# A change to a kernel

A Trainium2 kernel in raw Bass. Each change is traced through the code before it is run; then its result is given, and at the end why.

## The inputs

From the reference program:

~~~python
D_MODEL = 1024
BATCH = 1
SEQ = 256
DEPTH = 1
HEAD_DIM = 64
A_HEADS = 4
B_HEADS = 4
C_HEADS = 8
C_KV_HEADS = 2
A_W = A_HEADS * HEAD_DIM
B_W = B_HEADS * HEAD_DIM
C_QW = C_HEADS * HEAD_DIM
C_KVW = C_KV_HEADS * HEAD_DIM
N_BRANCH = 3
IN_SIZES = (A_W, A_W, A_W, B_W, B_W, B_W, B_HEADS, C_QW, C_KVW, C_KVW, D_MODEL, D_MODEL, D_MODEL)
IN_COLS = sum(IN_SIZES)
MOBA_BLOCK = 256
MOBA_TOPK = 3
Q_BLOCK = 128
WINDOW = 128
NUM_BUCKETS = 32
MAX_DISTANCE = 4096
D_FF = 2816
CONV_WIDTH = 3
EPS = 1e-6
NEG = -1e30
SCALE = HEAD_DIM ** -0.5
MEM_LEN = 256
D_MIX = D_MODEL
D_RWKV = D_MIX // 2
D_CONV = D_MIX - D_RWKV
RWKV_HEAD = 64
RWKV_HEADS = D_RWKV // RWKV_HEAD
CONV_WIDTH_2 = 31
DECAY_LORA = 64
AAA_LORA = 64
MV_LORA = 32
GATE_LORA = 128
XA_HEADS = 4
XA_HEAD_DIM = D_MODEL // XA_HEADS
D_FF_2 = -(-8 * D_MODEL // (3 * 256)) * 256
RMS_EPS = 1e-6
LN_EPS = 1e-5
GN_EPS = 64e-5
DECAY_SCALE = math.exp(-0.5)
N_RWKV_COLS = 3 * D_RWKV + DECAY_LORA + AAA_LORA + GATE_LORA
def setup_inputs(seed=0):
    out = dict(first_inputs(seed))
    for name, value in second_inputs(seed + 1).items():
        if name != "x":
            out[name + "_2"] = value
    return out
def setup_inputs(seed=0):
    import zlib
    import numpy as np
    out = dict(_drawn_inputs(seed))
    spreads = {}
    factors = {'sinks': 3.041, 'conv_b': 2.691, 'conv_ln_b_2': 4.463, 'k_k_2': 7.708, 'lnx_b_2': 5.841}
    for name, (base, spread) in spreads.items():
        noise = np.random.default_rng([zlib.crc32(name.encode()), seed]).standard_normal(out[name].shape)
        drawn = base * np.exp(spread * noise) if base else spread * noise
        out[name] = __import__('jax').numpy.asarray(drawn.astype(out[name].dtype))
    for name, factor in factors.items():
        out[name] = (out[name] * factor).astype(out[name].dtype)
    return out
~~~

## The kernel

This version passes the check below. Parts that the changes do not touch are left out, as marked.

~~~python
import math
from contextlib import ExitStack
import numpy as np
import concourse.bass as bass
from concourse import mybir
F32 = mybir.dt.float32
F32R = mybir.dt.float32r
ALU = mybir.AluOpType
ACT = mybir.ActivationFunctionType
AX = mybir.AxisListType
P = 128
T = 256
TT = T // P
D = 1024
KD = D // P
HD = 64
# ... lines 17 to 24 left out
CHUNK = 64
CHUNKS = T // CHUNK
TAPS = 31
NUM_BUCKETS = 32
BIAS_ROW = 384
RAW = 4
# ... lines 31 to 33 left out
STAGE_SLABS = (("qkv", 9), ("gates", 12), ("proj", 4), ("w_o", 4), ("up", 22), ("down", 11),
# ... lines 35 to 43 left out
FIRST_UNIT, _n = {}, 0
for _name, _count in STAGE_UNITS:
    FIRST_UNIT[_name] = _n
    _n += _count
UNIT_SIGNAL, _others = {}, 0
for _name, _count in STAGE_UNITS:
    for _i in range(_count):
# ... lines 51 to 54 left out
        if _slab is None:
            _others += 1
            UNIT_SIGNAL[FIRST_UNIT[_name] + _i] = ("out_ready", _others)
        else:
            UNIT_SIGNAL[FIRST_UNIT[_name] + _i] = ("slab_used", FIRST_SLAB[_name] + _slab + 1)
VEC_PARTS = (("ln1", 8), ("ln2", 8), ("g0", 8), ("g2", 8), ("g4", 8), ("mem_g", 8), ("mu", 14),
             ("tap", TAPS * 4), ("conv_b", 4), ("ln_g", 4), ("ln_b", 4), ("w0", 4), ("a0", 4),
             ("k_k", 4), ("k_a", 4), ("r_k", 4), ("lnx_g", 4), ("lnx_b", 4))
VEC, _n = {}, 0
for _name, _count in VEC_PARTS:
    VEC[_name] = _n
    _n += _count
VECS = _n
FILL = {"ln1": 0, "merged": 1, "ln2": 2, "g0": 3, "mem": 4, "mixed": 5, "g2": 6, "xa": 7, "g4": 8}
TRANSPOSED = ("ln1", "ln2", "g0", "mem", "g2", "g4")
STATS = {"ln1": 0, "ln2": 1, "ln_f": 2, "g0": 3, "mem": 4, "y1": 5, "g2": 6, "y3": 7, "g4": 8, "y5": 9}
# ... lines 71 to 76 stand in the diff
              ("incl_st", CHUNK), ("ident_st", CHUNK), ("scan", T), ("eps", 1), ("ln_eps", 1), ("gn_eps", 1),
              ("level0_t", CHUNK), *((f"level{i}", CHUNK) for i in range(LEVELS)),
              ("causal", 384), ("cum", 2 * P), ("turn", P))
# ... lines 80 to 84 left out
LATE_PARTS = (("ident32", 32), ("heads", 32), ("center", P), ("spread", 4 * P))
LATE_AT = _n = MASKS["causal"][0]
for _name, _count in LATE_PARTS:
# ... lines 88 to 94 stand in the diff
            *((f"{step}{c}", 4) for c in range(CHUNKS) for step in ("r", "u", "s")),
            ("gc", 10), ("gv", 128))
MEM_DONE, _n = {}, 0
# ... lines 98 to 101 left out
HEAD_GROUPS = (("A", 0), ("B", 4), ("C", 8), ("C", 12))
SEMAPHORES = (
# ... lines 104 to 107 left out
    "dve_step",
    "fb_split", "bias_ps_ready", "bias_row_ready", "z_ready", "e_ready",
    "log1p_ready", "neglog_ready", "cum_ready", "scores_ready", "scores_freed",
# ... lines 111 to 117 stand in the diff
    "feat_ready", "tok_ready", "tok_evac", "prod1_ready", "prod1_evac", "pvec_in", "fb_hi", "bonus_evac", "vb_ready",
    "z_mm", "l_mm", "z_st_ready", "tz_mm", "t_mm", "t_ready", "tt_ready",
    "mv_ready", "mv_evac", "r_mm", "r_evac", "u_mm", "u_evac", "s_mm", "s_ready", "y_mm", "y2_mm", "y2_evac", "ysum_ready",
# ... lines 121 to 126 left out
class Steps:
    def __init__(self, engine, semaphore):
        self.engine, self.semaphore, self.count, self.turn, self.per_turn = engine, semaphore, 0, None, 0
    def do(self, instruction):
        instruction.then_inc(self.semaphore, 1)
        self.count += 1
    def settle(self):
        if self.turn is None:
            self.engine.wait_ge(self.semaphore, self.count)
        else:
            self.engine.wait_ge(self.semaphore, self.turn * self.per_turn + self.count)
def build(nc, x_in, mem_in, weights, fb_w, pairs_vec, vec_in, rows_in, masks_in, late_in, onehot_in, table_in,
          row_small, lora_in, bias_scratch, out):
    with ExitStack() as ctx:
        def sb(name, shape, dt=F32, where=ctx):
            return where.enter_context(nc.sbuf_tensor(name, shape, dt))
        sems = {name: ctx.enter_context(nc.semaphore(name)) for name in SEMAPHORES}
        raw_in = [ctx.enter_context(nc.semaphore(f"raw_in_{s}")) for s in range(RAW)]
        out_freed = [sems["out_freed_0"], sems["out_freed_1"]]
        ps = ctx.enter_context(nc.psum_tensor("ps", [P, 8, 512], F32))
# ... lines 147 to 155 left out
        vec = sb("vec", [P, VECS])
# ... lines 157 to 162 left out
        def m(name):
            at, width = MASKS[name]
            return masks[:, at:at + width]
# ... lines 166 to 190 left out
        rw = sb("rw", [P, 12, 4 * T], F32, rwkv)
        glu = sb("glu", [P, 4, TAPS - 1 + T], F32, rwkv)
        cacc = sb("cacc", [P, 4, T], F32, rwkv)
        tok = sb("tok", [P, 3, TT, 512], F32, rwkv)
# ... lines 195 to 197 left out
        state = sb("state", [P, 2, 4, HD], F32, rwkv)
# ... lines 199 to 207 left out
        def mixed_tiles(i):
            if i == IN2["lora"]:
                return (wa[:, 0, :], 12), (wa[:, 1, :], 13)
            for name, mu in (("k", 4), ("r", 0), ("v", 8)):
                if i in IN2[name]:
                    t = 2 * IN2[name].index(i)
                    return (rt(name, t), mu + t), (rt(name, t + 1), mu + t + 1)
        lora_w = row_gain[:, :].rearrange("p (a n) -> p a n", a=2)
        SLOT = {"k": 0, "beta": 1, "a": 2, "P": 3, "w": 4, "Pinv": 5, "Pprev": 6, "tmp": 7, "r": 8,
                "kk": 9, "v": 10, "g": 11}
        def rwide(name):
            return rw[:, SLOT[name], :]
# ... lines 220 to 223 left out
        ru = rwide("Pprev").rearrange("p (a n) -> p a n", a=2)
        mv = rwide("Pinv").rearrange("p (a n) -> p a n", a=TT)
        LT = rwide("w").rearrange("p (u n) -> p u n", u=16)
        Z_st = glu[:, :, :].rearrange("p a n -> p (a n)")[:, 0:1024].rearrange("p (u n) -> p u n", u=16)
# ... lines 228 to 237 stand in the diff
        def banks(b, count):
            return ps[:, b:b + count, :].rearrange("p a n -> p (a n)")
        ident, ones_head, ones_all = m("ident"), m("ones_head"), m("ones_all")
        block = ctx.enter_context(nc.Block())
        @block.sync
        def _(sp):
# ... lines 244 to 252 left out
            with sp.Fori(0, turns) as turn:
                for s in range(RAW):
                    sp.wait_ge(sems["lo_ready"], turn * RAW + (s + 1))
                    src = weights[bass.ds(turn * RAW + (RAW + s), 1)].rearrange("a p n -> (a p) n")
                    sp.dma_start(raw[:, s, :], src).then_inc(raw_in[s], 16)
# ... lines 258 to 265 left out
        def _(pool):
            pool.dma_start(vec[:, :], vec_in).then_inc(sems["consts_in"], 16)
            for src, dst in ((fb_w, fbw[:, :]), (onehot_in, onehot[:, :, :]), (table_in, table[:, :]),
                             (row_small.partition_broadcast(P), small[:, :])):
                pool.dma_start(dst, src).then_inc(sems["small_in"], 16)
            def load_row_gain(n, free_after):
                if free_after:
# ... lines 273 to 278 stand in the diff
            pool.wait_ge(sems["bias_rows_out"], 32)
            for first, place, width in ((0, P, P), (P, 0, 2 * P)):
                src = bass.AP(bias_scratch.tensor, place, [[1, P], [BIAS_ROW, 12], [1, width]])
                pool.dma_start(bias[:, :, first:first + width], src).then_inc(sems["bias_in"], 16)
            pool.wait_ge(sems["x_ready"], X_READY["w_o"] + TT)
            pool.dma_start(pvec[:, :, :], pairs_vec).then_inc(sems["pvec_in"], 16)
# ... lines 285 to 291 stand in the diff
                    .then_inc(sems["taps_ready"], 1)
            pool.wait_ge(sems["x_ready"], X_READY["ln_f"] + TT)
            pool.dma_start(lora_w[:, :, :], lora_in).then_inc(sems["lora_in"], 16)
# ... lines 295 to 301 stand in the diff
                pool.wait_ge(sems["hi_ready"], n + 1)
                nc.gpsimd.tensor_tensor(w_lo[:, n % SPLIT, :], raw[:, n % RAW, :], w_hi[:, n % SPLIT, :].bitcast(F32),
                                        ALU.subtract).then_inc(sems["lo_ready"], 1)
# ... lines 305 to 307 left out
        def _(act):
            A = nc.scalar.activation
# ... lines 310 to 320 left out
            def sumsq(name, src, waits=None):
# ... lines 322 to 334 left out
            def fill_normed(name):
                z, col = TRANSPOSED.index(name), VEC["mem_g" if name == "mem" else name]
                for k in range(KD):
                    act.wait_ge(sems["xt_ready"], 4 * z + k // 2 + 1)
                    A(hT_hi[:, k, :], ps[:, transposed_bank(name, k), k % 2 * T:k % 2 * T + T], ACT.Copy,
                      scale=vec[:, col + k:col + k + 1]).then_inc(sems["hT_hi_ready"], 1)
            def unit(u, turn=0):
                signal, count = UNIT_SIGNAL[u]
                act.wait_ge(sems[signal], count + 4 * turn)
                return bank(u % 2)
            def evacuated(u, instruction):
                instruction.then_inc(out_freed[u % 2], 1)
            def wait_unit(u):
                act.wait_ge(out_freed[u % 2], u // 2 + 1)
# ... lines 349 to 361 left out
            for i, (dst, s) in enumerate(((0, scale), (2, 1.0), ("v", 0), (4, scale), (6, 1.0), ("v", 256),
                                          (8, scale), (10, scale), ("kv", 512))):
                splits(n0 + i + 1)
                src = unit(u0 + i).rearrange("p (a n) -> p a n", a=2)
# ... lines 366 to 377 left out
            def exps(g):
                act.wait_ge(sems["negmax_ready"], g + 1)
                for i in range(4):
                    for qt in range(TT):
                        s, e = (0, P) if qt == 0 else (P, 3 * P)
                        col = qt * 16 + 4 * g + i
                        A(sc[:, g % 2, i, s:e], sc[:, g % 2, i, s:e], ACT.Exp, bias=ast[:, 88 + col:89 + col],
                          accum_out=ast[:, 120 + col:121 + col]).then_inc(sems["probs_ready"], 1)
# ... lines 386 to 421 left out
            def up_pair(p, turn=0):
                n, u = FIRST_SLAB["up"] + 2 * p, FIRST_UNIT["up"] + 2 * p
                for s in range(2):
                    src = unit(u + s, turn)
                    if s == 0 and p >= 2:
                        act.wait_ge(sems["g_lo_ready"], p - 1 + 2 * turn)
                    for c in range(2):
                        col = 4 * (2 * s + c)
# ... lines 430 to 435 left out
                act.wait_ge(out_freed[u % 2], u // 2 + 1 + 2 * turn)
# ... lines 437 to 449 left out
            def mix_base(u, tiles):
                src = unit(u)
# ... lines 452 to 468 stand in the diff
                for t in range(4):
                    A(rt(name, t), banks(2 + 2 * j, 2)[:, t * T:(t + 1) * T], ACT.Sigmoid,
                      bias=vec[:, VEC[vec_name] + t:VEC[vec_name] + t + 1]).then_inc(sems["logw_ready"], 1)
            n0, u0 = FIRST_SLAB["in2"], FIRST_UNIT["in2"]
            for i in range(11):
                splits(n0 + i + 1)
                if i in IN2["gate"]:
                    half = IN2["gate"].index(i)
                    evacuated(u0 + i, A(rwide("tmp")[:, half * 512:half * 512 + 512], unit(u0 + i), ACT.Sigmoid))
                elif i not in IN2["value"]:
# ... lines 479 to 483 left out
                elif i == 2:
                    act.wait_ge(sems["mem_in"], 32)
                    sumsq("mem", lambda t: xn[:, t, :])
                elif i == 3:
                    lora_sigmoid(0, "w", "w0")
# ... lines 489 to 500 stand in the diff
                    A(rwide("Pprev"), rwide("Pprev"), ACT.Exp, scale=-DECAY_SCALE).then_inc(sems["decay_ready"], 1)
                    act.wait_ge(sems["decay_ready"], 1)
                    A(rwide("P"), rwide("P"), ACT.Exp, scale=-DECAY_SCALE).then_inc(sems["decay_ready"], 1)
# ... lines 504 to 512 stand in the diff
            to_token_rows(1, 1, 6)
            act.wait_ge(sems["cmean_used"], 1)
            A(csq.rearrange("p t n -> p (t n)"), cacc[:, :, :].rearrange("p a n -> p (a n)"), ACT.Square)\
                .then_inc(sems["csq_ready"], 1)
            n_m, u_m, n_o = FIRST_SLAB["mem"], FIRST_UNIT["mem"], FIRST_SLAB["out2"]
# ... lines 518 to 524 left out
            for t in range(4):
                A(rt("g", t), rt("g", t), ACT.Copy, scale=vec[:, VEC["lnx_g"] + t:VEC["lnx_g"] + t + 1])\
                    .then_inc(sems["gain_ready"], 1)
            act.wait_ge(sems["cn_ready"], 1)
            for t in range(4):
                A(cacc[:, t, :], cacc[:, t, :], ACT.Silu, bias=vec[:, VEC["ln_b"] + t:VEC["ln_b"] + t + 1],
                  scale=vec[:, VEC["ln_g"] + t:VEC["ln_g"] + t + 1]).then_inc(sems["csilu_ready"], 1)
            memory_units = [0]
            def memory_until(point):
                while memory_units[0] < MEM_DONE[point]:
                    i = memory_units[0]
                    if i < 4:
                        dst, src = kmT[:, 2 * i:2 * i + 2, :].rearrange("p a n -> p (a n)"), unit(u_m + i)
                    else:
                        dst = vm[:, :, (i - 4) * T:(i - 3) * T]
                        src = unit(u_m + i).rearrange("p (t n) -> p t n", t=TT)
# ... lines 541 to 557 left out
            for half in range(2):
                A(rwide("tmp")[:, half * 512:half * 512 + 512], bank(2 + half), ACT.Square).then_inc(sems["gsq_ready"], 1)
# ... lines 560 to 568 left out
            for t in range(4):
                A(hT_hi[:, t, :], cacc[:, t, :], ACT.Copy).then_inc(sems["hT_hi_ready"], 1)
# ... lines 571 to 582 left out
            def cross_exps(h):
                act.wait_ge(sems["xnegmax"], h + 1)
                for qt in range(TT):
                    col = 2 * h + qt
                    A(xs[:, h, qt, :], ps[:, 2 + h % 2, qt * T:(qt + 1) * T], ACT.Exp, bias=cst[:, 8 + col:9 + col],
                      accum_out=cst[:, 16 + col:17 + col]).then_inc(sems["xprobs"], 1)
# ... lines 589 to 609 left out
            def gu_pair(p, turn=0):
                n, u = FIRST_SLAB["gu2"] + 2 * p, FIRST_UNIT["gu2"] + 2 * p
                split(n + 1, turn)
                src = unit(u, turn)
                if p >= 2:
                    act.wait_ge(sems["g_lo_ready"], PAIRS + p - 1 + 2 * turn)
                A(ub[:, p % 2, 0, :, :].rearrange("p a n -> p (a n)"), src, ACT.Silu).then_inc(out_freed[u % 2], 1)
# ... lines 617 to 619 left out
            def gu_high(p, turn=0):
                u = FIRST_UNIT["gu2"] + 2 * p + 1
                act.wait_ge(out_freed[u % 2], u // 2 + 1 + 2 * turn)
# ... lines 623 to 633 left out
        def _(dve):
            V = nc.vector
            step = Steps(dve, sems["dve_step"])
# ... lines 637 to 645 left out
            def do(instruction):
                step.do(instruction)
            def settle():
                step.settle()
            def unit(u, turn=0):
                signal, count = UNIT_SIGNAL[u]
                dve.wait_ge(sems[signal], count + 4 * turn)
                return bank(u % 2)
            def evacuated(u, instruction):
                instruction.then_inc(out_freed[u % 2], 1)
            def wait_unit(u, turn=0):
                dve.wait_ge(out_freed[u % 2], u // 2 + 1 + 2 * turn)
# ... lines 658 to 668 left out
            def fill_normed(name, tiles=range(KD)):
                z, col = FILL[name], VEC["mem_g" if name == "mem" else name]
# ... lines 671 to 692 left out
            src = unit(u0 + 9)
# ... lines 694 to 701 left out
            V.tensor_scalar(ast[:, 16:24], ast[:, 16:24], 1.0, None, ALU.add).then_inc(sems["z_ready"], 1)
# ... lines 703 to 707 left out
            V.tensor_copy(neglog_wide[:, :, :, :], ast[:, 40:48].rearrange("p (t h) -> p t h", t=TT)
                          .unsqueeze(3).broadcast_to([P, TT, 4, P])).then_inc(sems["neglog_ready"], 1)
# ... lines 710 to 712 left out
            def maxima(g):
                kind, _ = HEAD_GROUPS[g]
                if g >= 2:
                    dve.wait_ge(sems["pT_ready"], 4 * (g - 1))
                for i in range(4):
                    h = 4 * g + i
                    dve.wait_ge(sems["scores_ready"], h + 1)
                    dst = sc[:, g % 2, i, :]
                    if kind == "B":
                        V.scalar_tensor_tensor(out=dst[:, 0:P], in0=ps[:, 2 + h % 2, 0:P], scalar=ast[:, 48 + i:49 + i],
                                               in1=m("causal")[:, 0:P], op0=ALU.add, op1=ALU.add)
                        V.scalar_tensor_tensor(out=dst[:, P:384], in0=ps[:, 2 + h % 2, P:384],
                                               scalar=ast[:, 52 + i:53 + i], in1=m("causal")[:, P:384],
                                               op0=ALU.add, op1=ALU.add).then_inc(sems["scores_freed"], 1)
# ... lines 727 to 777 left out
            wait_unit(FIRST_UNIT["gates"] + 11)
            wait_unit(FIRST_UNIT["gates"] + 10)
            for j in range(12):
                splits(n0 + (j // 4 + 1 if j < 8 else 3 + (j - 8) // 2) )
                branch, q = j // 4, j % 4
                gate = sig[:, 8 * branch + 2 * q:8 * branch + 2 * q + 2, :].rearrange("p a n -> p (a n)")
# ... lines 784 to 800 left out
            def add_acc(name):
                for t in range(TT):
# ... lines 803 to 806 left out
                    V.tensor_tensor(x[:, t, :], x[:, t, :], banks(4 + 2 * t, 2), ALU.add).then_inc(sems["x_ready"], 1)
# ... lines 808 to 816 left out
            def up_pair(p, turn=0):
                n, u = FIRST_SLAB["up"] + 2 * p, FIRST_UNIT["up"] + 2 * p
                for s in range(2):
                    src = unit(u + s, turn)
                    dve.wait_ge(sems["base_ready"], 4 * p + 2 * s + 2 + 8 * turn)
                    for tap in (1, 0):
                        lag = 2 - tap
                        for c in range(2):
                            dst = ub[:, p % 2, s, c, lag:T]
# ... lines 826 to 845 left out
            with dve.Fori(0, (PAIRS - 1) // 2) as turn:
                step.turn = turn
                up_pair(1, turn)
                up_pair(2, turn)
            step.turn = None
            step.count += step.per_turn * ((PAIRS - 1) // 2 - 1)
# ... lines 852 to 857 left out
                V.scalar_tensor_tensor(out=x[:, t, :], in0=x[:, t, :], scalar=inverse_rms("ln_f", t),
                                       in1=row_gain[:, :], op0=ALU.mult, op1=ALU.mult).then_inc(sems["x_ready"], 1)
            do(V.memset(glu[:, :, 0:TAPS - 1], 0.0))
# ... lines 861 to 866 stand in the diff
                if i in IN2["value"]:
                    half = IN2["value"].index(i)
                    src = unit(u0 + i)
                    wait_unit(u0 + i - 1)
                    gate = rwide("tmp")[:, half * 512:half * 512 + 512].rearrange("p (a n) -> p a n", a=2)
                    evacuated(u0 + i, V.tensor_tensor(glu[:, 2 * half:2 * half + 2, TAPS - 1:], gate,
                                                      src.rearrange("p (a n) -> p a n", a=2), ALU.mult))
                elif i not in IN2["gate"]:
                    src = unit(u0 + i)
                    mixed[0] += 2
                    dve.wait_ge(sems["shift_base"], mixed[0])
                    for c, (dst, mu) in enumerate(mixed_tiles(i)):
                        ins = V.scalar_tensor_tensor(out=dst[:, 1:T], in0=src[:, c * T:(c + 1) * T - 1],
                                                     scalar=vec[:, VEC["mu"] + mu:VEC["mu"] + mu + 1], in1=dst[:, 1:T],
# ... lines 881 to 884 left out
                elif i == 4:
# ... lines 886 to 891 left out
                    dve.wait_ge(sems["logw_ready"], 4)
                    for t in range(4):
                        do(V.tensor_tensor_scan(out=rt("P", t), data0=m("scan"), data1=rt("w", t), initial=0.0,
                                                op0=ALU.mult, op1=ALU.add))
                    settle()
                    V.tensor_tensor(rwide("Pprev"), rwide("P"), rwide("w"), ALU.subtract).then_inc(sems["cum2_ready"], 1)
                elif i == 5:
                    dve.wait_ge(sems["logw_ready"], 8)
                    for t in range(4):
                        do(V.tensor_scalar(rt("beta", t), rt("a", t), -1.0, vec[:, VEC["k_a"] + t:VEC["k_a"] + t + 1],
                                           ALU.add, ALU.mult))
# ... lines 903 to 914 left out
                    do(V.tensor_tensor(rwide("beta"), rwide("a"), rwide("Pinv"), ALU.mult))
                    do(V.tensor_copy(pc[:, :, :], r4("P")[:, :, CHUNK - 1:T:CHUNK]))
                elif i == 8:
# ... lines 918 to 920 left out
                    do(V.tensor_tensor(rwide("beta"), rwide("beta"), rwide("kk"), ALU.mult))
                    do(V.tensor_tensor(rwide("kk"), rwide("kk"), rwide("Pprev"), ALU.mult))
                    wait_unit(u0 + 8)
                    settle()
                    for t in range(4):
                        ins = V.scalar_tensor_tensor(out=rt("Pprev", t), in0=rt("r", t),
                                                     scalar=vec[:, VEC["r_k"] + t:VEC["r_k"] + t + 1],
# ... lines 928 to 930 left out
                    settle()
                    do(V.tensor_tensor(rwide("k"), rwide("k"), rwide("Pinv"), ALU.mult))
                    V.tensor_tensor(rwide("r"), rwide("r"), rwide("P"), ALU.mult).then_inc(sems["feat_ready"], 1)
                elif i == 10:
                    dve.wait_ge(sems["cmean_ready"], 1)
# ... lines 936 to 941 stand in the diff
            def masked(i):
                dst, mask = products[i]
                dve.wait_ge(sems["prod1_ready"], i + 1)
                V.tensor_tensor(dst, banks(PAIR_BANK[i], 2).rearrange("p (u n) -> p u n", u=16),
                                m(mask).unsqueeze(1).broadcast_to([P, 16, CHUNK]), ALU.mult)\
                    .then_inc(sems["prod1_evac"], 1)
            masked(0)
            unit_st = m("ident_st").unsqueeze(1).broadcast_to([P, 8, CHUNK])
            for q in range(2):
                us = slice(8 * q, 8 * q + 8)
                dve.wait_ge(sems["prod1_evac"], 1)
                do(V.tensor_tensor(tt_st[:, us, :], LT[:, us, :], m("level0_t").unsqueeze(1).broadcast_to([P, 8, CHUNK]),
                                   ALU.mult))
                settle()
# ... lines 956 to 972 left out
            V.tensor_tensor(rwide("v"), banks(0, 2), rwide("v"), ALU.mult).then_inc(sems["bonus_evac"], 1)
# ... lines 974 to 1001 left out
            for c in range(CHUNKS):
                rows = slice(64 * (c % 2), 64 * (c % 2) + 64)
# ... lines 1004 to 1008 left out
                else:
                    dve.wait_ge(sems["r_mm"], c)
                    V.tensor_tensor(own[1], ps[rows, 2:4, 0:256].rearrange("p e (t n) -> p e t n", t=4), own[0],
                                    ALU.add).then_inc(sems["r_evac"], 1)
# ... lines 1013 to 1015 left out
                V.tensor_scalar(ru[rows, 1, :], ps[rows, 4, :], -1.0, None, ALU.mult).then_inc(sems["u_evac"], 1)
# ... lines 1017 to 1030 left out
            V.tensor_tensor(rwide("w"), rwide("w"), banks(6, 2), ALU.add).then_inc(sems["ysum_ready"], 1)
            dve.wait_ge(sems["gain_ready"], 4)
            for half in range(2):
                span = slice(half * 512, half * 512 + 512)
                dve.wait_ge(sems["gsq_ready"], half + 1)
# ... lines 1036 to 1041 left out
            for half in range(2):
                span = slice(half * 512, half * 512 + 512)
                dve.wait_ge(sems["gb_ready"], half + 1)
# ... lines 1045 to 1056 left out
            def add_normed(name, acc, gain):
                dve.wait_ge(sems["row_gain_in"], 16 * (gain + 1))
                for t in range(TT):
# ... lines 1060 to 1062 left out
                    V.tensor_tensor(x[:, t, :], x[:, t, :], xn[:, t, :], ALU.add).then_inc(sems["x_ready"], 1)
# ... lines 1064 to 1096 left out
            def gu_pair(p, turn=0):
# ... lines 1098 to 1102 left out
                src = unit(u + 1, turn)
# ... lines 1104 to 1115 left out
        def _(pe):
            mm = nc.tensor.matmul
# ... lines 1118 to 1122 left out
            def bank_free(u, turn=0):
                if u >= 2:
                    pe.wait_ge(out_freed[u % 2], u // 2 + 2 * turn)
# ... lines 1126 to 1155 left out
            def token_products(name, left, ready):
                n0, count = FIRST_SLAB[name], dict(STAGE_SLABS)[name]
# ... lines 1158 to 1212 left out
            mm(ps[:, 7, 4:8], tri, ast[:, 44:48], start=False, stop=True).then_inc(sems["cum_ready"], 1)
            def scores(g):
                kind, _ = HEAD_GROUPS[g]
                for i in range(4):
# ... lines 1217 to 1219 left out
                    rows = slice(64 * (i % 2), 64 * (i % 2) + 64)
                    qtile, ktile = {"A": (i // 2, 2 + i // 2), "B": (4 + i // 2, 6 + i // 2),
                                    "C": (8 + 2 * (g - 2) + i // 2, 12)}[kind]
                    dst = bank(2 + h % 2)
# ... lines 1224 to 1244 left out
            def weighted_values(h):
                g, i = divmod(h, 4)
                o, rows = h // 2, slice(64 * (h % 2), 64 * (h % 2) + 64)
                col = {"A": 64 * i, "B": 256 + 64 * i, "C": 512 + 64 * (i % 2)}[HEAD_GROUPS[g][0]]
# ... lines 1249 to 1254 left out
            for u in (u0 + 8, u0 + 9):
                pe.wait_ge(out_freed[u % 2], u // 2 + 1)
# ... lines 1257 to 1271 left out
            for j in range(12):
                s, q = (j // 4, j % 4) if j < 8 else (2 + (j - 8) // 2, (j - 8) % 2)
                hi, lo = slab(n0 + s)
                first, depth, width = ((0, 2, D), (2, 2, D), (4, 4, 512), (4, 4, 512))[s]
# ... lines 1276 to 1296 left out
            def loras():
                pe.wait_ge(sems["lora_in"], 16)
                pe.wait_ge(sems["lora_ready"], 2)
                for i, (rows, j) in enumerate(((slice(0, 64), 0), (slice(64, 128), 0), (slice(0, 128), 1))):
# ... lines 1301 to 1303 left out
                    last.then_inc(sems["lora_out"], 1)
            def head_rows(b, name, signal):
                for t in range(4):
                    last = mm(ps[32 * t:32 * t + 32, b, 0:T], m("heads"), rt(name, t), start=True, stop=True)
                last.then_inc(sems[signal], 1)
            def spread(b, signal):
                for t in range(4):
                    last = mm(banks(b, 2)[:, t * T:(t + 1) * T], m("spread")[:, t * P:(t + 1) * P], rs[:, :],
# ... lines 1312 to 1314 left out
            def to_tokens(b, name):
                for mt in range(TT):
                    for t in range(4):
# ... lines 1318 to 1330 stand in the diff
                                tap = TAPS_PER_GROUP * j + r
# ... lines 1332 to 1345 stand in the diff
            for i in range(11):
# ... lines 1347 to 1369 stand in the diff
            PAIR_BANK = (2, 4, 4, 6)
            def pair_products(i):
                left, right = (("beta", "kk"), ("k", "kk"), ("k", "r"), ("beta", "r"))[i]
                for t in range(4):
                    for mt in range(TT):
                        for e in range(2):
                            for half in range(2):
                                rows, cols = slice(64 * e, 64 * e + 64), slice((2 * mt + half) * CHUNK, (2 * mt + half + 1) * CHUNK)
                                at = (2 * t + mt) * CHUNK
                                last = mm(ps[64 * half:64 * half + 64, PAIR_BANK[i] + e, at:at + CHUNK],
                                          rt(left, t)[rows, cols], rt(right, t)[rows, cols], start=True, stop=True)
# ... lines 1381 to 1408 left out
            memory = memory_groups()
            def fill(point):
# ... lines 1411 to 1419 stand in the diff
            to_tokens(0, "v")
            pe.wait_ge(sems["prod1_evac"], 1)
            for q in range(2):
                blockwise(2 + q, LT, lambda rows, u: m("ident_st")[rows, :], q).then_inc(sems["l_mm"], 1)
            pe.wait_ge(sems["csq_ready"], 1)
            for t in range(4):
                last = mm(ps[:, 4, 0:T], ones_all, csq[:, t, :], start=(t == 0), stop=(t == 3))
            last.then_inc(sems["cvar_ready"], 1)
            pe.wait_ge(sems["tok_evac"], 1)
            to_tokens(6, "beta")
# ... lines 1430 to 1465 left out
            for c in range(CHUNKS):
                mt, rows = c // 2, slice(64 * (c % 2), 64 * (c % 2) + 64)
# ... lines 1468 to 1474 left out
            for c in range(CHUNKS):
                mt, rows = c // 2, slice(64 * (c % 2), 64 * (c % 2) + 64)
# ... lines 1477 to 1507 left out
                for t, e in heads:
                    at, er, u = (2 * t + e) * 64, slice(64 * e, 64 * e + 64), 8 * e + 2 * t + mt
                    dst = banks(6, 2)[er, t * T + c * CHUNK:t * T + (c + 1) * CHUNK]
# ... lines 1511 to 1530 left out
            for u in (u0 + 2, u0 + 3):
                pe.wait_ge(out_freed[u % 2], u // 2 + 1)
# ... lines 1533 to 1603 left out
def kernel(**inputs):
# ... lines 1605 to 1607 left out
    def columns(w):
        return w.reshape(KD, P, -1, 256).transpose(2, 1, 0, 3).reshape(-1, P, SLAB)
    def rows(w):
        return w.reshape(-1, 2, P, D).transpose(0, 2, 1, 3).reshape(-1, P, SLAB)
# ... lines 1612 to 1615 left out
    up, gu = columns(v["w_up"][0]), columns(v["w_gu_2"][0])
    in2 = columns(v["w_in_first_2"])
    wkv = v["wkv_2"][0]
    def interleaved(slabs):
        return slabs.reshape(2, PAIRS, P, SLAB).transpose(1, 0, 2, 3).reshape(2 * PAIRS, P, SLAB)
    weights = np.concatenate([
# ... lines 1622 to 1628 stand in the diff
    gains = v["norm_gains_2"][0]
    vec = np.concatenate([a.reshape(-1, P) for a in (
        v["ln1"], v["ln2"], gains[0], gains[2], gains[4], v["mem_norm_g_2"], v["mu_first_2"], v["conv_w_2"][0],
# ... lines 1632 to 1638 left out
    lora = np.stack([np.concatenate([v["w_up_2"][0], v["a_up_2"][0]]), v["g_up_2"][0]], axis=1)
    fb = w_in[:, 1536:1540].reshape(KD, P, 4).transpose(1, 0, 2).reshape(P, KD * 4)
    masks, late, onehot = shape_constants()
    arrays = {"x": v["x"], "mem": v["mem_2"], "weights": weights, "fb_w": fb, "pairs_vec": pairs_vec, "vec": vec,
# ... lines 1643 to 1653 left out
~~~

## The check

Each version is built for the chip and then run in the instruction-level simulator with its race detector on. The run must end, and the outputs must be finite and agree with the reference within bounds. A version can fail by a data race, a semaphore race, a deadlock, NaN or inf, wrong values, a read of memory that it has not written, or a refusal by the build. The simulator fills memory that was never written with NaN and refuses most reads of bytes that still belong to an earlier tile.

## Change 1, to the kernel above

~~~diff
--- before.py
+++ after.py
@@ -71,6 +71,7 @@
 ACCS = {"w_o": 0, "down": 1, "out2": 2, "wo2": 3, "down2": 4}
 X_READY = {"w_o": 0, "down": 2, "ln_f": 4, "y1": 6, "y3": 8, "y5": 10}
 LEVELS = 6
+PE_TILES = 2
 TAP_GROUPS = 4
 TAPS_PER_GROUP = 8
 MASK_PARTS = (("ident", P), ("ones_head", P), ("ones_all", P), ("strict_st", CHUNK),
@@ -88,7 +89,7 @@
     MASKS[_name] = (_n, _count)
     _n += _count
 LATE_COLS = _n - LATE_AT
-IN2 = {"lora": 0, "gate": (1, 5), "value": (2, 6), "k": (3, 4), "r": (7, 8), "v": (9, 10)}
+IN2 = {"lora": 0, "gate": (5, 1), "value": (6, 2), "k": (3, 4), "r": (7, 8), "v": (9, 10)}
 MEM_GROUPS = 16
 MEM_FILL = (("q2", 5), ("t2", 4), ("z3", 5), ("q3", 5), ("t3", 4), ("z4", 5), ("q4", 5), ("t4", 4),
             ("z5", 5), ("q5", 5), ("mv", 4),
@@ -111,7 +112,7 @@
     "negmax_ready", "probs_ready", "sink_ready", "norm_ready", "pT_ready", "pT_evac", "pv_ready",
     "oT_hi_ready", "oT_lo_ready", "merged_ready",
     "base_ready", "silu_ready", "prod_ready", "g_hi_ready", "g_lo_ready",
-    "late_in", "taps_ready", "shift_base", "conv_mm", "conv_evac", "conv_sum", "cacc_ready", "cmean_ready",
+    "late_in", "taps_ready", "shift_base", "conv_mm", "conv_evac", "conv_sum", "conv_dve", "pool_step", "conv_pool", "cacc_ready", "cmean_ready",
     "cmean_used", "csq_ready", "cvar_ready", "crstd_ready", "cn_ready", "csilu_ready",
     "lora_in", "lora_ready", "lora_out", "logw_ready", "cum2_ready", "decay_ready", "kk_ready",
     "kksq_ready", "kksum_ready", "kkmax_ready", "kkrs_ready", "kkinv_ready", "kkb_ready", "rk_ready", "bonus_ready",
@@ -228,10 +229,11 @@
         T_st = rwide("tmp").rearrange("p (u n) -> p u n", u=16)
         tt_st = rwide("a").rearrange("p (u n) -> p u n", u=16)
         by_k, by_kr, by_br = stk[:, 0, :, :], stk[:, 1, :, :], rwide("P").rearrange("p (u n) -> p u n", u=16)
-        tap_homes = (tok[:, 0, :, :].rearrange("p a n -> p (a n)"), tok[:, 1, :, :].rearrange("p a n -> p (a n)"),
-                     tok[:, 2, :, :].rearrange("p a n -> p (a n)"), rwide("v"))
+        tap_homes = (tok[:, 0, :, :].rearrange("p a n -> p (a n)"), rwide("v"))
         tap_diag = [home[:, 0:TAPS * 32].rearrange("p (k n) -> p k n", k=TAPS) for home in tap_homes]
         partial = stk[:, :, :, :].rearrange("p a u n -> p (a u n)").rearrange("p (i n) -> p i n", i=4)
+        odd_taps = state[:, 0, :, :].rearrange("p t n -> p (t n)")
+        tap_prod, tap_sum = (tok[:, i, :, :].rearrange("p a n -> p (a n)").rearrange("p (k n) -> p k n", k=4) for i in (1, 2))
         csq = tok[:, 2, :, :].rearrange("p a n -> p (a n)").rearrange("p (t n) -> p t n", t=4)
         def bank(b):
             return ps[:, b, :]
@@ -273,6 +275,33 @@
                     pool.wait_ge(sems["x_ready"], free_after)
                 pool.dma_start(row_gain[:, :], rows_in[n].partition_broadcast(P)).then_inc(sems["row_gain_in"], 16)
             load_row_gain(0, 0)
+            def pool_taps():
+                pool.wait_ge(sems["lora_out"], 3)
+                u = FIRST_UNIT["in2"] + IN2["value"][1]
+                pool.wait_ge(out_freed[u % 2], u // 2 + 1)
+                step = Steps(pool, sems["pool_step"])
+                t = 3
+                for tap in range(0, TAPS, 4):
+                    count = min(4, TAPS - tap)
+                    one = glu[:, t, tap:tap + T]
+                    shifted = bass.AP(one.tensor, one.offset, [one.ap[0], [1, count], [1, T]])
+                    col = VEC["tap"] + 4 * tap + t
+                    taps = vec[:, col:col + 4 * count - 3:4].unsqueeze(2).broadcast_to([P, count, T])
+                    dst = tap_prod if tap else tap_sum
+                    if tap:
+                        step.settle()
+                    step.do(nc.gpsimd.tensor_tensor(dst[:, 0:count, :], shifted, taps, ALU.mult))
+                    if tap:
+                        step.settle()
+                        step.do(nc.gpsimd.tensor_tensor(tap_sum[:, 0:count, :], tap_sum[:, 0:count, :], tap_prod[:, 0:count, :],
+                                                        ALU.add))
+                step.settle()
+                step.do(nc.gpsimd.tensor_tensor(tap_prod[:, 0:2, :], tap_sum[:, 0:2, :], tap_sum[:, 2:4, :], ALU.add))
+                step.settle()
+                step.do(nc.gpsimd.tensor_tensor(tap_sum[:, 0, :], tap_prod[:, 0, :], tap_prod[:, 1, :], ALU.add))
+                step.settle()
+                nc.gpsimd.tensor_scalar(cacc[:, t, :], tap_sum[:, 0, :], vec[:, VEC["conv_b"] + t:VEC["conv_b"] + t + 1], None,
+                                        ALU.add).then_inc(sems["conv_pool"], 1)
             pool.wait_ge(sems["bias_row_ready"], 2)
             pool.dma_start(bias_scratch[0:4, :], bias_row[0:4, 0, :]).then_inc(sems["bias_rows_out"], 16)
             pool.dma_start(bias_scratch[4:12, :], bias_row[0:8, 1, :]).then_inc(sems["bias_rows_out"], 16)
@@ -285,7 +314,7 @@
             pool.dma_start(masks[:, LATE_AT:LATE_AT + LATE_COLS], late_in).then_inc(sems["late_in"], 16)
             pool.wait_ge(sems["late_in"], 16)
             pool.wait_ge(sems["x_ready"], X_READY["down"] + TT)
-            for t in range(4):
+            for t in range(PE_TILES):
                 taps = vec[:, VEC["tap"] + t:VEC["tap"] + 4 * TAPS:4]
                 nc.gpsimd.tensor_tensor(tap_diag[t], m("ident32").unsqueeze(1).broadcast_to([P, TAPS, 32]),
                                         taps.unsqueeze(2).broadcast_to([P, TAPS, 32]), ALU.mult)\
@@ -295,7 +324,7 @@
             pool.wait_ge(sems["xt_ready"], 4 * (TRANSPOSED.index("g0") + 1))
             for t in range(TT):
                 pool.dma_start(xn[:, t, :], mem_in[0, t * P:(t + 1) * P, :]).then_inc(sems["mem_in"], 16)
-            pool.wait_ge(sems["lora_out"], 3)
+            pool_taps()
             load_row_gain(1, 0)
             pool.wait_ge(sems["lo_ready"], FIRST_SLAB["mem"])
             for n in range(FIRST_SLAB["mem"], FIRST_SLAB["out2"]):
@@ -452,17 +481,14 @@
                 for c, (dst, mu) in enumerate(tiles):
                     A(dst, src[:, c * T:(c + 1) * T], ACT.Copy, scale=omu[:, mu:mu + 1])\
                         .then_inc(sems["shift_base"], 1)
-            def conv_out(half):
-                act.wait_ge(sems["conv_mm"], half + 1)
-                if half == 1:
-                    act.wait_ge(sems["conv_sum"], 1)
+            def conv_out():
+                act.wait_ge(sems["conv_mm"], 1)
                 for i in range(4):
                     A(partial[:, i, :], bank(4 + i), ACT.Copy).then_inc(sems["conv_evac"], 1)
-            def conv_total(half):
-                act.wait_ge(sems["conv_sum"], half + 1)
-                for j in range(2):
-                    t = 2 * half + j
-                    A(cacc[:, t, :], ps[:, 2 + 2 * half, j * T:(j + 1) * T], ACT.Identity,
+            def conv_total():
+                act.wait_ge(sems["conv_sum"], 1)
+                for t in range(PE_TILES):
+                    A(cacc[:, t, :], ps[:, 4, t * T:(t + 1) * T], ACT.Identity,
                       bias=vec[:, VEC["conv_b"] + t:VEC["conv_b"] + t + 1]).then_inc(sems["cacc_ready"], 1)
             def lora_sigmoid(j, name, vec_name):
                 act.wait_ge(sems["lora_out"], j + 1)
@@ -489,12 +515,9 @@
                     lora_sigmoid(1, "a", "a0")
                     act.wait_ge(sems["lora_out"], 3)
                     A(rwide("g"), banks(6, 2), ACT.Copy).then_inc(sems["logw_ready"], 1)
-                elif i == 4:
-                    conv_out(0)
                 elif i == 5:
                     act.wait_ge(sems["kk_ready"], 1)
                     A(rwide("r"), rwide("kk"), ACT.Square).then_inc(sems["kksq_ready"], 1)
-                    conv_total(0)
                 elif i == 6:
                     act.wait_ge(sems["cum2_ready"], 1)
                     A(rwide("Pinv"), rwide("P"), ACT.Exp, scale=DECAY_SCALE).then_inc(sems["decay_ready"], 1)
@@ -504,9 +527,9 @@
                     act.wait_ge(sems["kkmax_ready"], 1)
                     A(rs[:, :], rs[:, :], ACT.Sqrt).then_inc(sems["kkrs_ready"], 1)
                 elif i == 7:
-                    conv_out(1)
+                    conv_out()
                 elif i == 8:
-                    conv_total(1)
+                    conv_total()
             def to_token_rows(n, i, b):
                 act.wait_ge(sems["tok_ready"], n)
                 A(tok[:, i, :, :].rearrange("p a n -> p (a n)"), banks(b, 2), ACT.Copy).then_inc(sems["tok_evac"], 1)
@@ -861,6 +884,30 @@
             normed("g0")
             fill_normed("g0")
             n0, u0 = FIRST_SLAB["in2"], FIRST_UNIT["in2"]
+            tap_pairs = [0]
+            def conv_taps(pairs):
+                t = 2
+                for _ in range(pairs):
+                    first = 2 * tap_pairs[0]
+                    tap_pairs[0] += 1
+                    if first:
+                        settle()
+                    for tap in (first, first + 1):
+                        if tap == TAPS:
+                            settle()
+                            V.tensor_tensor(cacc[:, t, :], cacc[:, t, :], odd_taps, ALU.add).then_inc(sems["conv_dve"], 1)
+                            break
+                        dst = odd_taps if tap % 2 else cacc[:, t, :]
+                        src, col = glu[:, t, tap:tap + T], VEC["tap"] + 4 * tap + t
+                        if tap == 0:
+                            do(V.tensor_scalar(dst, src, vec[:, col:col + 1], vec[:, VEC["conv_b"] + t:VEC["conv_b"] + t + 1],
+                                               ALU.mult, ALU.add))
+                        elif tap == 1:
+                            do(V.tensor_scalar(dst, src, vec[:, col:col + 1], None, ALU.mult))
+                        else:
+                            do(V.scalar_tensor_tensor(out=dst, in0=src, scalar=vec[:, col:col + 1], in1=dst, op0=ALU.mult,
+                                                      op1=ALU.add))
+            TAP_PLAN = {2: 2, 3: 2, 4: 1, 5: 3, 6: 4, 7: 3, 8: 1}
             mixed = [0]
             for i in range(11):
                 splits(min(n0 + i + 1, FIRST_SLAB["mem"] - 1))
@@ -936,6 +983,10 @@
                     src = ps[:, 5, 0:T].unsqueeze(1).broadcast_to([P, 4, T])
                     V.scalar_tensor_tensor(out=cacc[:, :, :], in0=src, scalar=-1.0 / 512, in1=cacc[:, :, :], op0=ALU.mult,
                                            op1=ALU.add).then_inc(sems["cmean_used"], 1)
+                if i == IN2["value"][1]:
+                    wait_unit(u0 + i)
+                if i in TAP_PLAN:
+                    conv_taps(TAP_PLAN[i])
             next_slab[0] = FIRST_SLAB["out2"]
             products = ((LT, "strict_st"), (by_k, "strict_st"), (by_kr, "incl_st"), (by_br, "incl_st"))
             PAIR_BANK = (2, 4, 4, 6)
@@ -1318,13 +1369,11 @@
                         last = nc.tensor.transpose(ps[:, b + mt, t * P:(t + 1) * P], rt(name, t)[:, mt * P:(mt + 1) * P],
                                                    ident)
                 last.then_inc(sems["tok_ready"], 1)
-            def convolve(half):
-                pe.wait_ge(sems["taps_ready"], 2 * half + 2)
-                u = FIRST_UNIT["in2"] + IN2["value"][half]
+            def convolve():
+                pe.wait_ge(sems["taps_ready"], PE_TILES)
+                u = FIRST_UNIT["in2"] + IN2["value"][0]
                 pe.wait_ge(out_freed[u % 2], u // 2 + 1)
-                if half == 1:
-                    pe.wait_ge(sems["conv_evac"], 4)
-                for t in (2 * half, 2 * half + 1):
+                for t in range(PE_TILES):
                     for r in range(TAPS_PER_GROUP):
                         for i in range(4):
                             for j in range(TAP_GROUPS):
@@ -1332,14 +1381,14 @@
                                 if tap == TAPS:
                                     continue
                                 rows = slice(32 * i, 32 * i + 32)
-                                last = mm(ps[32 * j:32 * j + 32, 4 + i, t % 2 * T:t % 2 * T + T], tap_diag[t][rows, tap, :],
+                                last = mm(ps[32 * j:32 * j + 32, 4 + i, t * T:t * T + T], tap_diag[t][rows, tap, :],
                                           glu[rows, t, tap:tap + T], start=(r == 0),
                                           stop=(r == TAPS_PER_GROUP - 1 or tap == TAPS - 1))
                 last.then_inc(sems["conv_mm"], 1)
-            def conv_totals(half):
-                pe.wait_ge(sems["conv_evac"], 4 * half + 4)
+            def conv_totals():
+                pe.wait_ge(sems["conv_evac"], 4)
                 for i in range(4):
-                    last = mm(ps[32 * i:32 * i + 32, 2 + 2 * half, :], m("ident32"), partial[:, i, :], start=True, stop=True)
+                    last = mm(ps[32 * i:32 * i + 32, 4, :], m("ident32"), partial[:, i, :], start=True, stop=True)
                 last.then_inc(sems["conv_sum"], 1)
             n0, u0 = FIRST_SLAB["in2"], FIRST_UNIT["in2"]
             pe.wait_ge(sems["late_in"], 16)
@@ -1347,23 +1396,20 @@
                 used(features(n0 + i, u0 + i, FILL["g0"] if i == 0 else None))
                 if i == 2:
                     loras()
-                elif i == 4:
-                    pe.wait_ge(sems["logw_ready"], 9)
-                    convolve(0)
-                elif i == 5:
-                    conv_totals(0)
                 elif i == 6:
                     pe.wait_ge(sems["kksq_ready"], 1)
                     head_rows(3, "r", "kksum_ready")
                 elif i == 7:
-                    convolve(1)
+                    pe.wait_ge(sems["logw_ready"], 9)
+                    convolve()
                 elif i == 8:
                     pe.wait_ge(sems["kkinv_ready"], 1)
-                    pe.wait_ge(sems["cacc_ready"], 2)
                     spread(2, "kkb_ready")
-                    conv_totals(1)
+                    conv_totals()
                 elif i == 9:
-                    pe.wait_ge(sems["cacc_ready"], 4)
+                    pe.wait_ge(sems["cacc_ready"], PE_TILES)
+                    pe.wait_ge(sems["conv_dve"], 1)
+                    pe.wait_ge(sems["conv_pool"], 1)
                     for t in range(4):
                         last = mm(ps[:, 5, 0:T], ones_all, cacc[:, t, :], start=(t == 0), stop=(t == 3))
                     last.then_inc(sems["cmean_ready"], 1)
@@ -1411,9 +1457,8 @@
                 for _ in range(dict(MEM_FILL)[point]):
                     next(memory, None)
             pe.wait_ge(sems["feat_ready"], 1)
-            pe.wait_ge(sems["cacc_ready"], 2)
             pair_products(0)
-            pe.wait_ge(sems["conv_evac"], 8)
+            pe.wait_ge(sems["conv_evac"], 4)
             to_tokens(6, "k")
             for u in (u0 + 9, u0 + 10):
                 pe.wait_ge(out_freed[u % 2], u // 2 + 1)
@@ -1622,7 +1667,7 @@
         columns(w_in[:, 0:1536]), columns(qc), columns(w_in[:, 2052:2308]), columns(w_in[:, 2308:]),
         rows(v["w_pa"][0]), rows(v["w_pb"][0]), w_pc.transpose(2, 1, 0, 3).reshape(2, P, SLAB), rows(v["w_o"][0]),
         interleaved(up), rows(v["w_down"][0]),
-        in2[[10, 2, 0, 6, 7, 3, 1, 4, 5, 8, 9]], columns(wkv), rows(v["w_out_2"][0]), columns(v["wq_2"][0]), rows(v["wo_2"][0]),
+        in2[[10, 3, 1, 6, 7, 2, 0, 4, 5, 8, 9]], columns(wkv), rows(v["w_out_2"][0]), columns(v["wq_2"][0]), rows(v["wo_2"][0]),
         interleaved(gu), rows(v["w_down_2"][0])])
     taps = np.concatenate([v["conv_w"][0], v["conv_b"]], axis=0)
     pairs_vec = taps.reshape(4, 2, PAIRS, 2, P).transpose(4, 2, 1, 3, 0).reshape(P, PAIRS, 16)
~~~

### Trace

1. The hunks in order.
- `PE_TILES = 2` is added.
- `IN2` swaps the halves of gate, (5, 1), and value, (6, 2).
- Semaphores `conv_dve`, `pool_step` and `conv_pool` are added.
- `tap_homes` shrinks to tok 0 and `rwide("v")`. `odd_taps` is state half 0. `tap_prod` and `tap_sum` are tok 1 and tok 2.
- `pool_taps` convolves tile 3 on GpSimd into `cacc[:, 3]`.
- The `tap_diag` loop is cut to two tiles, and the call replaces the bare `lora_out` wait.
- ACT does one `conv_out` (i=7) and one `conv_total` (i=8).
- DVE gains `conv_taps` for tile 2.
- PE does one `convolve` (i=7) and one `conv_totals` in bank 4 (i=8); several waits move or go.
- The host order of the `in2` slabs changes.

2. Do slab order and halves still agree? The old list put column 2 at i=1 (gate half 0), 0 at i=2 (value half 0), 3 at i=5 and 1 at i=6. The new list puts 3 at i=1, 1 at i=2, 2 at i=5 and 0 at i=6. `IN2["gate"].index(1)` is 1 and `IN2["value"].index(2)` is 1, so i=2 fills `glu[:, 2:4]` from `tmp[:, 512:1024]`. At i=6, half 0 fills `glu[:, 0:2]`. Both sides match.

3. Pool arithmetic. Taps start at 0, 4, ..., 28, with count 4 except 3 at tap 28. There `shifted` reaches 28+2+256 = 286 elements, exactly the row length 30+256. The coefficient slice for tap 28 is col = base+115 to stop col+9, giving offsets 115, 119, 123: three values inside the 124 columns. Tap 0 writes all four rows of `tap_sum`; tap 28 adds only rows 0 to 2, leaving row 3 intact. The folds are 4 to 2, then 2 to 1, then the bias. All 31 taps are summed, and every byte read was written.

4. Pool ordering. Each multiply after tap 0 is preceded by `step.settle()`, each add too, and the folds as well. `Steps.do` counts every instruction on `pool_step`, so a settle waits for all of them. This satisfies the Trainium skill's GPSIMD page, which says consecutive Pool instructions are no barrier between cores. No operand is in PSUM. The overlapping `shifted` pattern is only read, with partitions in dim 0.

5. Who writes what the Pool reads? `glu[:, 3, 30:]` is written by DVE at i=2 with `evacuated`, and the Pool waits `u // 2 + 1` on that parity. The pad memset is an earlier DVE instruction, and VectorE's queue is FIFO. The old `convolve` relied on the same DVE order, and the shown code relies on it elsewhere: `k` is written by a `do` just before the `feat_ready` increment that releases PE. The wait count cannot be met by a later unit, since PE takes a bank again only after `bank_free`.

6. Who touches `tap_prod` and `tap_sum` next? Tok 1 is overwritten by `to_token_rows(1, 1, 6)` after `tok_ready`, and PE reaches `to_tokens(6, "k")` only after its i=9 wait on `conv_pool`. Tok 2 becomes `csq`, after `cmean_used`, which follows `cmean_ready`, which follows the same wait. Neither is now a `tap_diag` home. Ordered.

7. `tap_diag` lifetimes. Tile 0 in tok 0 and tile 1 in `rwide("v")` are read by `convolve` at PE i=7. ACT writes `v` at i=9 after `unit(u0 + 9)`, signalled by PE work issued after that convolve; matmuls complete in program order. Tok 0 is refilled only after a later `tok_ready`. `taps_ready` reaches 2, and the wait is 2.

8. DVE tap plan. The sum 2+2+1+3+4+3+1 is 16 pairs. Pair 0 starts `cacc[:, 2]` with tap 0 plus bias and `odd_taps` with tap 1. Pair 1 settles, then adds taps 2 and 3 to separate buffers. A middle pair, first=14, does the same with 14 and 15. The last, first=30, does tap 30, then tap 31 equals `TAPS`: settle, add, `conv_dve`. Each pair's read-after-write is covered by settle. Before pair 0, `wait_unit(u0 + 2)` covers the freshly written `glu`. The pad memset was issued before `normed("g0")`, whose steps are left out; many instructions and waits lie between.

9. Does `odd_taps` spoil the recurrent state? It is live from i=2 to i=8. The scan starts later, and at c=0 no r product is awaited (`dve.wait_ge(sems["r_mm"], c)` stands in the `else`). A state initialisation, if any, is in left-out lines; the lines around the glu memset and `normed("g0")` hold none. No conflict is shown. Width 4*64 = 256 equals `T`.

10. PSUM bank 3: PE used to wait `logw_ready` 9 at i=4, and that wait now sits at i=7, after `head_rows(3, ...)` at i=6. Could this overwrite lora output that ACT still reads? `head_rows` waits `kksq_ready`, incremented by ACT at i=5, behind all the lora sigmoids and the `g` copy of i=3. ACT is strict FIFO and its update fires on completion of that later ACTIVATE. The reads are finished. Closed by ACT order.

11. Banks 4 to 7. `convolve` waits 9 on `logw_ready`, so the lora evacuations are done. Row tiles i go to separate banks 4+i, so no two row tiles share a bank. Columns `t * T` are 0 and 256; tile 1's `start` clears bits only after tile 0's sums finished. `conv_totals` overwrites bank 4 after four `conv_evac`; its four writes use K=128 and distinct quadrants. ACT reads bank 4 and gives `cacc_ready` 2, awaited at i=9.

12. Removed waits. `cacc_ready` 2 before `spread(2)` and `pair_products(0)` guarded bank 2, which the convolution no longer uses. `spread` itself follows `kkinv_ready`, and `pair_products(0)` follows `feat_ready`, whose DVE work used `kkb`. `conv_evac` 8 becomes 4 for banks 6 and 7. `cmean` in bank 5 follows `conv_evac` 4. Printed lines contain no leftover wait for four `cacc_ready` or eight `conv_evac`.

13. Is there a cycle? The Pool issues `mem_in` DMAs before `pool_taps`, so ACT's i=2 `mem_in` wait is met. `pool_taps` needs only `lora_out` 3 and the unit of i=2. The Pool's later slab splits begin at the "mem" slabs, not needed by PE before i=9. PE i=7 needs `glu` half 0 from DVE i=6, which needs ACT's gate at i=5. ACT i=7 waits PE i=7; ACT i=8 waits PE i=8, which needs `conv_evac` from ACT i=7 and `kkinv_ready`. PE i=9 needs DVE i=8, which needs `kkb_ready` from PE i=8. All arrows point backwards in i.

14. Remaining conditions. `cacc` tiles 0-1, 2 and 3 are written by ACT, DVE and Pool, disjointly, and PE waits for all three. `tmp` halves trade places; unseen uses of `tmp` lie in left-out lines. Three semaphores are added, and the printed list is partial. The skill does not list GpSimd `tensor_scalar` with a pointer scalar among common operations, nor refuse it.

15. No fault is found. The riskiest new access is PE's `head_rows` into bank 3 ahead of the moved `logw_ready` wait, closed by `pe.wait_ge(sems["kksq_ready"], 1)` behind ACT's FIFO. The GpSimd reuse of tok 1 and 2 is closed by `pe.wait_ge(sems["conv_pool"], 1)`. Residual risk lies in left-out uses of `state` and `tmp`. The forecast is a pass.

Verdict before the run: it passes the check (chance of passing: 82 in 100).

### Result

The version passed the check. It also gave the right result on a Trainium2 chip.

## Why change 1 passed

A near version failed with a data race:

~~~text
RaceCondition: Single-core race (core 0)
WRITE(rw) without proper synchronization with prior op WRITE(rw) which is DVE instruction #374, but this WRITE is only synchronized with DVE instructions through #371.
Prior Instruction I-1906 : DVE TensorScalarPtr out=[dt.float32@rw_set+1024:[[12288, 128], [1, 256]]] in=[dt.float32@glu_set+581:[[1144, 128], [1, 256]], dt.float32@vec_set+100:[[226, 128], [1, 1]], dt.float32@rw_set+1024:[[12288, 128], [1, 256]]] op0=AluOpType.mult reverse0=False op1=AluOpType.add reverse1=False apply_transpose=False is_tensor_scalar_addr=False is_scalar_tensor_tensor=True is_tensor_tensor_scan=False negate_second_output=False  update:S[dve_step]++1
[cut]
~~~

From that version to this one:

~~~diff
--- before.py
+++ after.py
@@ -233,5 +233,5 @@
         tap_diag = [home[:, 0:TAPS * 32].rearrange("p (k n) -> p k n", k=TAPS) for home in tap_homes]
         partial = stk[:, :, :, :].rearrange("p a u n -> p (a u n)").rearrange("p (i n) -> p i n", i=4)
-        odd_taps = rwide("beta")[:, 0:T]
+        odd_taps = state[:, 0, :, :].rearrange("p t n -> p (t n)")
         tap_prod, tap_sum = (tok[:, i, :, :].rearrange("p a n -> p (a n)").rearrange("p (k n) -> p k n", k=4) for i in (1, 2))
         csq = tok[:, 2, :, :].rearrange("p a n -> p (a n)").rearrange("p (t n) -> p t n", t=4)
~~~

The fragile place is `odd_taps`, the DVE's accumulator for odd taps, live from i=2 until the final add at i=8. No other printed write may land in its bytes during that span.

The near version kept it in `rwide("beta")[:, 0:T]`. The message's prior write is a DVE multiply-add into `rw_set+1024`, which is beta tile 0 (slot 1 times 4*256). Its inputs `glu_set+581` = 2*286+9 and `vec_set+100` = 62+36+2 identify t=2, tap 9. That is the last tap written at i=4, since the plan has then run five pairs (2+2+1).

The cut message does not name the second write. Likely it is `do(V.tensor_scalar(rt("beta", t), rt("a", t), -1.0, ...` for t=0 at i=5, with no wait reaching #374 (the writer is synchronized only through #371). The deciding rule comes from the message: a later DVE write to the same bytes needs a wait or an explicit drain that covers the earlier DVE one. A wait alone would not have saved the values: beta's own use begins at i=5 while odd taps still accumulate (not run).

Here the line is `odd_taps = state[:, 0, :, :].rearrange("p t n -> p (t n)")`. No printed write touches `state` between i=2 and i=8; the run bears this out in the simulator, and the chip gave the right result separately.

The trace in hindsight. The forecast was right. Steps 8 and 9 decided it: settles inside each tap chain, and an `odd_taps` home whose other use comes later. Step 15 ranked `head_rows` into bank 3 as riskiest, while the near run broke on the home of `odd_taps`.

Step 13 is false in "All arrows point backwards in i": ACT i=7 waits on PE i=7, and ACT i=8 and DVE i=8 on PE i=8. No printed PE wait in either trip looks back at ACT or DVE work of the same trip, but the producer of `kkinv_ready` is in left-out lines; that the run ended shows that there is no deadlock.

Steps 5 and 8 (pad memset), 9 (state initialisation) and 14 (`tmp` users, semaphore total, GpSimd `tensor_scalar`) rested on left-out lines or silence. The pass settles these for this program.

To carry over. When a convolution is spread over loop trips between other work, check the accumulator's borrowed buffer against every write from first tap to final add, including unsettled writes by the same DVE.
